# A change to a kernel

A Trainium2 kernel in raw Bass. Each change is traced through the code before it is run; then its result is given, and at the end why.

## The inputs

From the reference program:

~~~python
D_MODEL = 1024
BATCH = 1
SEQ = 512
DEPTH = 2
CHUNK = 64
N_A_LAYERS = DEPTH // 2
N_B_LAYERS = DEPTH - N_A_LAYERS
MLA_HEADS = 8
Q_LORA = 384
KV_LORA = 256
NOPE_DIM = 128
ROPE_DIM = 64
V_DIM = 128
ROPE_THETA = 10000.0
Q_BLOCK = 128
B_HEADS = 16
B_HEAD_DIM = 64
LEFT_CHUNKS = 8
BAND = (LEFT_CHUNKS + 1) * CHUNK
MAX_REL = 256
REL_TABLE = MAX_REL + CHUNK
D_FF = -(-8 * D_MODEL // (3 * 256)) * 256
EPS = 1e-6
DEPTH_2 = 1
N_HEADS = 8
HEAD_DIM = 64
N_KV_GROUPS = 2
HEADS_PER_GROUP = N_HEADS // N_KV_GROUPS
ATTN_WIDTH = N_HEADS * HEAD_DIM
KV_WIDTH = N_KV_GROUPS * HEAD_DIM
CMP_BLOCK = 32
CMP_STRIDE = 16
CMP_HIDDEN = 128
SEL_BLOCK = 64
SEL_TOP = 16
WINDOW = 512
Q_CHUNK = 64
FORCE_BONUS = 1.0e4
NEG_INF = -1.0e30
CONV_CH = 512
CONV_WIDTH = 31
FFN_DIM = 2816
FFN_CONV_WIDTH = 3
NORM_EPS = 1e-6
IN_SIZES = (ATTN_WIDTH, KV_WIDTH, KV_WIDTH, KV_WIDTH, KV_WIDTH, KV_WIDTH, KV_WIDTH,
            3 * N_HEADS, 2 * CONV_CH, 2 * D_MODEL)
N_IN = sum(IN_SIZES)
def setup_inputs(seed=0):
    out = dict(first_inputs(seed))
    for name, value in second_inputs(seed + 1).items():
        if name != "x":
            out[name + "_2"] = value
    return out
def setup_inputs(seed=0):
    import zlib
    import numpy as np
    out = dict(_drawn_inputs(seed))
    spreads = {}
    factors = {'norm1_g_2': 4.783,
     'cmp_pe_k_2': 8.0,
     'cmp_pe_v_2': 7.585,
     'cmp_k_w1_2': 5.377,
     'cmp_k_w2_2': 5.47,
     'conv_dw_b_2': 8.0,
     'conv_ln_g_2': 5.845,
     'conv_ln_b_2': 22.098,
     'norm2_g_2': 2.827,
     'ffn_dw_b_2': 7.447}
    for name, (base, spread) in spreads.items():
        noise = np.random.default_rng([zlib.crc32(name.encode()), seed]).standard_normal(out[name].shape)
        drawn = base * np.exp(spread * noise) if base else spread * noise
        out[name] = __import__('jax').numpy.asarray(drawn.astype(out[name].dtype))
    for name, factor in factors.items():
        out[name] = (out[name] * factor).astype(out[name].dtype)
    return out
~~~

## The kernel

This version passes the check below. Parts that the changes do not touch are left out, as marked.

~~~python
import numpy as np
import concourse.bass as bass
from concourse import mybir
from concourse.alu_op_type import AluOpType as ALU
F32 = mybir.dt.float32
F32R = mybir.dt.float32r
I32 = mybir.dt.int32
ACT = mybir.ActivationFunctionType
AX = mybir.AxisListType
P = 128
T = 512
D = 1024
KD = D // P
FF = 2816
KF = FF // P
# ... lines 16 to 22 left out
N_CMP, CMP_STRIDE, CMP_BLOCK = 31, 16, 32
# ... lines 24 to 27 left out
HUGE = 3.0e38
# ... lines 29 to 32 left out
    at = 0
# ... lines 34 to 45 left out
        for half in range(2):
# ... lines 47 to 66 left out
        for half in range(2):
# ... lines 68 to 99 left out
        for half in range(2):
# ... lines 101 to 115 left out
    at, where = 0, {}
# ... lines 117 to 131 left out
        at, n = CONST_AT[name]
# ... lines 133 to 141 left out
    end = np.arange(32) * CMP_STRIDE + CMP_BLOCK - 1
# ... lines 143 to 146 left out
    half = ROPE // 2
# ... lines 148 to 151 left out
class Signal:
    def __init__(self, nc, name, unit=1):
        self.sem, self.unit, self.value, self.after, self.known = nc.alloc_semaphore(name), unit, 0, {}, False
    def done(self, *keys):
        self.value += self.unit
        for key in keys:
            self.after[key] = self.value
        return self.sem, self.unit
    def at(self, key):
        return self.sem, self.after[key] if self.known else 1
    def again(self):
        self.value, self.known = 0, True
class Count:
    def wait_ge(self, sem, value):
        return self
    def then_inc(self, sem, value):
        return self
# ... lines 169 to 172 left out
def build(nc, x_in, pos_in, stream, gains_in, consts_in, rel_in, w1_in, out):
    n_units = weight_units(None)[0]
    KB = 1024
# ... lines 176 to 178 left out
    HH, HL = X + 16 * KB, X + 32 * KB
    WR = X + 48 * KB
    Y = WR + 24 * KB
    R = Y + 16 * KB
    C = R + 88 * KB
    x = sb("x", [P, KD, T], X)
    hh = sb("hh", [P, KD, T], HH, F32R)
    hl = sb("hl", [P, KD, T], HL, F32R)
# ... lines 187 to 190 left out
    fh = sb("fh", [P, KF, T], R, F32R)
    fl = sb("fl", [P, KF, T], R + 44 * KB, F32R)
    oh = sb("oh", [P, KD, T], R, F32R)
    ol = sb("ol", [P, KD, T], R + 16 * KB, F32R)
# ... lines 195 to 231 left out
    tmp = [sb(f"tmp{j}", [P, T], C + 2 * KB * j) for j in range(8)]
# ... lines 233 to 241 left out
    stat = sb("stat", [P, 64], C3)
# ... lines 243 to 250 left out
    bank = [nc.alloc_psum_tensor(f"bank{j}", [P, T], F32) for j in range(8)]
    def cc(name, a=0, n=None):
        o, w = CONST_AT[name]
        return cst[:, o + a:o + a + (w if n is None else n)]
    def gg(name, k=0, n=1):
        return gn[:, GAIN_AT[name][0] + k:GAIN_AT[name][0] + k + n]
    ident, ones = cc("ident"), cc("ones")
# ... lines 258 to 265 left out
    out_put = [Signal(nc, f"out_stored{j}", 16) for j in range(2)]
    w_hi, w_lo = Signal(nc, "weight_high"), Signal(nc, "weight_low")
    proj, summed = Signal(nc, "projected"), Signal(nc, "summed")
    scored, turned, mixed = Signal(nc, "scored"), Signal(nc, "transposed"), Signal(nc, "mixed")
    high, squared, expd = Signal(nc, "high_part"), Signal(nc, "squared"), Signal(nc, "exponent")
# ... lines 271 to 280 stand in the diff
    OWN_AT = {"F0": (72, 80, 64), "B": (0, 8, 16), "F1": (48, 56, 36, 40), "C": (0, 8, 16)}
    slot, before, last_in = [], [], {}
    for u in range(n_units):
# ... lines 284 to 314 left out
    def round_unit(e):
        u = turn["act"]
        turn["act"] += 1
        if u >= n_units:
            return
        e.wait_ge(*raw_in[u % 2].at(u))
        if before[u] is not None:
            e.wait_ge(*proj.at(("unit", before[u])))
        own_slot_free(e, u)
        e.activation(slot[u][0][:, :], raw[u % 2][:, :], ACT.Copy).then_inc(*w_hi.done(u))
# ... lines 325 to 333 left out
    def first_low_dve(e, u):
        e.wait_ge(*w_hi.at(u))
        e.tensor_tensor(slot[u][1][:, :], raw[u % 2][:, :], slot[u][0][:, :].bitcast(F32), ALU.subtract)\
            .then_inc(*first_low.done(u))
    def next_unit(e):
        u = turn["pe"]
# ... lines 340 to 350 stand in the diff
            if k in between:
                between[k]()
            mm = product(e, u, k, bank[bk][:, :], hb[:, k, :], lb[:, k, :], k == 0, k == ks - 1)
        mm.then_inc(*proj.done(key, ("unit", u)))
# ... lines 355 to 367 left out
    def dve_min(e, n, t, pb, st, bias, scale):
        b, c = SPOT[t]
        e.tensor_tensor_reduce(out=pb[:, PO[t]:PO[t] + W(t)], in0=bank[b][:, c:c + W(t)], in1=bias[:, T - W(t):T],
                               scale=-scale, scalar=HUGE, op0=ALU.add, op1=ALU.min,
# ... lines 372 to 386 left out
    def dve_normalise(e, n, pb, st, gate=None, order=ORDER, between=None):
# ... lines 388 to 419 left out
    def pe_times_v(e, n, vf, r0, r1, first=True, last=True):
# ... lines 421 to 440 left out
    def act_square(e, dst, src, key):
        e.activation(dst[:, :], src, ACT.Square).then_inc(*squared.done(key))
# ... lines 443 to 501 left out
        for _ in range(16):
# ... lines 503 to 618 left out
        e.tensor_scalar(stat[:, 44:48], stat[:, 32:36], EPS, None, ALU.mult).then_inc(*stats.done("eps"))
# ... lines 620 to 637 left out
    SCALE_A = float(NOPE + ROPE) ** -0.5
# ... lines 639 to 643 left out
    def rope_dve(e, key, src, dst, between=None):
# ... lines 645 to 761 left out
        for i, (at, w) in enumerate(((0, 512), (512, 512), (1024, 256))):
# ... lines 763 to 786 left out
        u, at = mla_unit_pe(e, 1, 0, (0,))
# ... lines 788 to 883 left out
    OUT_BANK = (5, 6) + tuple(m % 2 for m in range(2, KD))
    def out_blocks_pe(e, u, m, ks):
        for k in ks:
            mm = product(e, u, k, bank[OUT_BANK[m]][:, :], oh[:, k, :], ol[:, k, :], k == 0, k == KD - 1)
        return mm
    def fill_clock(e, n, bk):
        for _ in range(n):
            e.matmul(bank[bk][:, 0:P], ones, ident, start=True, stop=True)
    def token_sums_pe(e, bk, src, first, last, w=P):
        for t in range(QT):
            mm = e.matmul(bank[bk][:, t * w:(t + 1) * w], src[:, t * P:(t + 1) * P], ones[:, 0:w], start=first and t == 0,
                          stop=last and t == QT - 1, skip_group_check=True)
        return mm
    def wide_sums(bk):
        return bank[bk][:, :].rearrange("p (t c) -> p t c", c=P)[:, :, 0]
    def spread_tokens_pe(e, bk, key, col):
        e.wait_ge(*stats.at((key, "tokens")))
        for t in range(QT):
            mm = e.matmul(bank[bk][:, t * P:(t + 1) * P], stat[:, col + t:col + t + 1].to_broadcast([P, P]), ident,
                          start=True, stop=True)
        mm.then_inc(*summed.done((key, "inverse")))
    def add_square(e, key, m, through):
        e.wait_ge(*squared.at((key, m)))
        if m > 1:
            e.wait_ge(*formed.at((key, "sq", m - 1)))
        e.tensor_tensor(tmp[7][:, :], tmp[7][:, :], through[m % len(through)][:, :], ALU.add).then_inc(*formed.done((key, "sq", m)))
    def square_tile(e, key, m, src, through):
# ... lines 911 to 935 stand in the diff
        out_blocks_pe(e, u, n, range(ahead))
# ... lines 937 to 951 stand in the diff
                round_unit(e)
            if m in ((1, 2, 3) if key == "oA" else (1,)):
                round_unit(e)
            e.wait_ge(*evicted.at((key, m)))
            square_tile(e, key, m, y[:, m, :], bank[2:4])
            if m == 2:
                root_table_act(e, key)
# ... lines 959 to 1007 stand in the diff
        token_sums_pe(e, 6, tmp[7], True, True).then_inc(*summed.done((key, KD - 1)))
        of_low(KD - 1, 0)
        of_low(KD - 1, 1)
    def project_and_root_pe(e, bk, hb, lb, out_key, key):
        u = next_unit(e)
        for k in range(KD):
            if k == 1:
# ... lines 1015 to 1032 stand in the diff
        e.wait_ge(*summed.at((key, KD - 1)))
        e.activation(stat[:, 16:20], wide_sums(6), ACT.Sqrt, scale=1.0 / D, bias=cc("eps"))\
            .then_inc(*made.done((key, "root")))
        round_unit(e)
        e.wait_ge(*summed.at((key, "inverse")))
# ... lines 1038 to 1065 stand in the diff
        e.wait_ge(*made.at((key, "root")))
        e.reciprocal(stat[:, 16:20], stat[:, 16:20]).then_inc(*stats.done((key, "tokens")))
        if between:
            e.wait_ge(*stats.at((key, "tokens")))
# ... lines 1070 to 1072 left out
    def ffn_pe(e, key, conv):
# ... lines 1074 to 1086 left out
        for half in range(2):
            for kk in range(KF // 2 - (LAST_UNITS if conv and half else 0)):
                u = next_unit(e)
                if (half, kk) == (0, 0):
                    e.wait_ge(*low.at((key, KF - 2)))
# ... lines 1092 to 1103 stand in the diff
                if not end:
# ... lines 1105 to 1115 stand in the diff
    LAST_WITH = ((1, 1, 3, 3), (1, 1, 2, 3))
    def half_sums_pe(e, key, half):
        e.wait_ge(*formed.at((key, "sq", KD - 2, half)))
# ... lines 1119 to 1132 left out
        bk, col = LAST_SPOT[half][m]
        return bank[bk][:, col:col + T // 2]
    def last_units_pe(e, key):
        def part(u, i, r, m, half, last):
            c, kk = HALVES[half], begin + 2 * i + r
# ... lines 1138 to 1142 left out
        for half in range(2):
# ... lines 1144 to 1157 left out
    def last_squares_act(e, key):
        for half, c in enumerate(HALVES):
            for m in range(4, KD):
                e.wait_ge(*evicted.at((key, "down", m, half)))
                act_square(e, tmp[0 if m == KD - 1 else m - 3][:, c], x[:, m, c], (key, m, half))
                if (half, m) == (1, 6):
                    half_root_act(e, key, 0)
        half_root_act(e, key, 1)
# ... lines 1166 to 1176 left out
        e.tensor_tensor(x[:, m, c], last_spot(m - 4, half), x[:, m, c], ALU.add).then_inc(*evicted.done((key, "down", m, half)))
# ... lines 1178 to 1186 left out
        e.tensor_tensor(tmp[7][:, c], tmp[7][:, c], tmp[m - 3][:, c], ALU.add).then_inc(*formed.done((key, "sq", m, half)))
# ... lines 1188 to 1197 left out
    def last_dve(e, key):
        for m in range(4, KD):
            e.wait_ge(*proj.at((key, "down", m)))
            e.tensor_tensor(x[:, m, :], bank[m][:, :], x[:, m, :], ALU.add).then_inc(*evicted.done((key, "most", m)))
        for m in range(4, KD):
            last_evict_dve(e, key, m, 0)
        for m in range(4, KD):
            last_evict_dve(e, key, m, 1)
        half_inverse_dve(e, key, 0)
        half_out_dve(e, key, 0, range(4))
        half_inverse_dve(e, key, 1)
        half_out_dve(e, key, 0, range(4, KD))
        half_out_dve(e, key, 1, range(KD))
# ... lines 1211 to 1215 left out
    def ffn_act(e, key, conv):
        for j in range(KF):
            if j >= (1 if conv else 3):
                round_unit(e)
            if conv:
                for r, part in enumerate(("gate", "up")):
# ... lines 1222 to 1226 left out
                    e.activation(bank[4 + r][:, :], tmp[2 + r][:, :], ACT.Identity, scale=gg("fdw", (r * KF + j) * 3 + 2),
                                 bias=gg("fdwb", r * KF + j)).then_inc(*made.done((key, part, j)))
# ... lines 1229 to 1235 left out
        for half in range(2):
            if half:
                root_table_act(e, (key, "down"))
            for kk in range(KF // 2 - (half if conv else 2 * half)):
# ... lines 1240 to 1259 stand in the diff
            for r, part in enumerate(("gate", "up")):
                e.wait_ge(*proj.at((key, part, j)))
                if j and not conv:
                    e.wait_ge(*(low.at((key, j - 1)) if r else formed.at((key, "product", j - 1))))
# ... lines 1264 to 1278 left out
            else:
                e.wait_ge(*evicted.at((key, "up", j)))
            e.tensor_tensor(u[:, :], (bank[5] if conv else u)[:, :], g[:, :], ALU.mult).then_inc(*formed.done((key, "product", j)))
            e.wait_ge(*formed.at((key, "product", j)))
            e.tensor_scalar(fh[:, j, :], u[:, :], 1.0, None, ALU.mult).then_inc(*formed.done((key, "high", j)))
# ... lines 1284 to 1306 stand in the diff
    TURNED_IN = ((0, 1, 4), (2, 3, 7))
    PT_AT = {0: 0, 1: 512, 3: 896, 2: 1024}
    def pair_scores_pe(e, n, qf, kf):
# ... lines 1310 to 1315 left out
    def pair_mins_dve(e, n, h, pb, bias, scale, order=ORDER):
        st = 16 * h
        for t in order:
            bk, c = PAIR_SPOT[h, t]
            e.wait_ge(*scored.at((n, h, bk)))
            e.tensor_tensor_reduce(out=pb[:, PO[t]:PO[t] + W(t)], in0=bank[bk][:, c:c + W(t)], in1=bias[:, T - W(t):T],
                                   scale=-scale, scalar=HUGE, op0=ALU.add, op1=ALU.min,
# ... lines 1323 to 1354 left out
    def b_mins_dve(e, p, h):
        e.wait_ge(*bias_got[h].at(p))
        corner = biasB[h][0:CHUNK, T - CHUNK:T]
        e.tensor_scalar(corner, corner, 0.0, MASKED, ALU.mult, ALU.add).then_inc(*formed.done(("B", p, h, "mask")))
        e.wait_ge(*formed.at(("B", p, h, "mask")))
# ... lines 1360 to 1366 stand in the diff
            e.matmul(bk[:, :], hh[:, k, t * P:(t + 1) * P], w[:, (k % 2) * T:(k % 2 + 1) * T],
                     start=k == 0 and w is slot[u][0], stop=False, skip_group_check=True)
    def values_low_pe(e, u, g, k, t):
# ... lines 1370 to 1383 stand in the diff
                token_sums_pe(e, 6, tmp[7], True, True).then_inc(*summed.done(("j1", KD - 1)))
            e.wait_ge(*low.at(("j1", k)))
            for t in range(QT):
                mm = values_low_pe(e, u, 0, k, t)
# ... lines 1388 to 1391 left out
        for k in range(KD):
            if k % 2 == 0:
                u = next_unit(e)
            if k == 1:
# ... lines 1396 to 1402 stand in the diff
                    mm.then_inc(*proj.done(("vt", 1, t)))
            if k % 2:
                mm.then_inc(*(proj.done(("vt", 1, QT - 1), ("unit", u)) if k == KD - 1 else proj.done(("unit", u))))
        e.wait_ge(*evicted.at(("vt", 0, QT - 1)))
        project(e, 5, hh, hl, ("kB", 0))
# ... lines 1408 to 1414 stand in the diff
            e.activation(h2h[:, k, :], x[:, k, :], ACT.Copy, scale=gg("pre1", k)).then_inc(*high.done(("j1", "second", k)))
            if k in (1, 4, 6):
                round_unit(e)
        for _ in range(2):
            round_unit(e)
    def values_dve(e, g):
        for t in range(QT):
            e.wait_ge(*proj.at(("vt", g, t)))
# ... lines 1423 to 1429 stand in the diff
        for bk, dst, key in ((5, kB[0], ("kB", 0)), (1, qB[0], ("qB", 0))):
            e.wait_ge(*proj.at(key))
            dve_scale(e, bk, rs[0], dst[:, :], key)
# ... lines 1433 to 1474 left out
    def b_dve(e):
        b_first_dve(e)
        for p in range(PAIRS_B):
# ... lines 1478 to 1486 left out
            e.wait_ge(*mixed.at(("B", p)))
            e.tensor_scalar(oh[:, p, :], bank[7][:, :], 1.0, None, ALU.mult).then_inc(*formed.done(("B", p, "high")))
# ... lines 1489 to 1495 stand in the diff
                project(e, 0, hh, hl, ("za", c))
                e.wait_ge(*evicted.at(("zg", c - 1)))
                project(e, 1, hh, hl, ("zg", c))
# ... lines 1499 to 1540 left out
    def compress_pe(e, s):
# ... lines 1542 to 1544 left out
        sums = bank[2 + s][:, 0:66].rearrange("p (g n) -> p g n", g=2)
# ... lines 1546 to 1550 left out
    def compress_act(e, s):
        e.wait_ge(*evicted.at(("pe", s)))
        e.activation(hid[s][:, 0:2 * N_CMP].rearrange("p (g n) -> p g n", g=2),
                     bank[2 + s][:, 0:66].rearrange("p (g n) -> p g n", g=2)[:, :, 1:32], ACT.Gelu_apprx_tanh,
                     bias=stat[:, 60 + s:61 + s]).then_inc(*made.done(("hid", s)))
    def compress_dve(e, s):
# ... lines 1557 to 1559 left out
        e.tensor_tensor(stat[:, 60 + s:61 + s], stat[:, 60 + s:61 + s], bank[2 + s][:, 32:33], ALU.add).then_inc(*evicted.done(("pe", s)))
    def compress_positions_dve(e, s):
        for col, n in ((0, 0), (33, 8)):
# ... lines 1563 to 1569 stand in the diff
        conv_sigmoid_act(e, 0)
        gate_act(e, 0)
# ... lines 1572 to 1654 left out
        e.tensor_tensor(gsig[:, i, :], bank[bk][:, :], rs[0][:, :], ALU.mult).then_inc(*evicted.done(("gate", i)))
# ... lines 1656 to 1661 left out
    def conv_in_dve(e, c):
        e.wait_ge(*proj.at(("za", c)))
        dve_scale(e, 0, rs[0], tmp[2][:, :], ("za", c))
        e.wait_ge(*proj.at(("zg", c)))
        dve_scale(e, 1, rs[0], tmp[3][:, :], ("zg", c))
    def conv_product_dve(e, c):
# ... lines 1668 to 1674 stand in the diff
            e.memset(zpad[j][:, 0:TAPS - 1], 0.0).then_inc(*formed.done(("zero", j)))
        conv_in_dve(e, 0)
# ... lines 1677 to 1694 left out
            e.tensor_tensor(zc[:, c, :], tmp[4][:, :], into[1][:, :], ALU.add).then_inc(*formed.done(("conv", c)))
# ... lines 1696 to 1712 left out
            e.tensor_tensor(zc[:, c, :], zc[:, c, :], rs[2][:, :], ALU.mult).then_inc(*formed.done(("unit", c)))
# ... lines 1714 to 1799 left out
        gate = gtok[:, :, 6 * p:6 * p + 6].rearrange("p t (e b) -> p t e b", b=3)[:, :, :, 0]
# ... lines 1801 to 1994 left out
    def sync_program(e):
        x_v = x_in.rearrange("(k p) t -> p k t", p=P)
        e.dma_start(raw[0][:, :], stream[0, :, :]).then_inc(*raw_in[0].done(0))
        for i, k in enumerate(X_PIECES):
            if i == 3:
                e.dma_start(raw[1][:, :], stream[1, :, :]).then_inc(*raw_in[1].done(1))
            last = (X_PIECES + (KD,))[i + 1]
# ... lines 2002 to 2006 left out
    def tensor_program(e):
        latents_pe(e)
# ... lines 2009 to 2020 stand in the diff
        ffn_pe(e, "F2", True)
    def scalar_program(e):
# ... lines 2023 to 2033 stand in the diff
        ffn_act(e, "F2", True)
        store_half(e, 1)
# ... lines 2036 to 2050 left out
        turn.update(pe=0, act=0, turn_pe=0, turn_act=0)
# ... lines 2052 to 2076 left out
def kernel(**inputs):
# ... lines 2078 to 2112 left out
    args = [nc.dram_tensor(n, v.shape, mybir.dt.from_np(v.dtype), kind="ExternalInput").ap() for n, v in arrays.items()]
    args.append(nc.dram_tensor("out", (D, T), F32, kind="ExternalOutput").ap())
# ... lines 2115 to 2117 left out
~~~

## The check

Each version is built for the chip and then run in the instruction-level simulator with its race detector on. The run must end, and the outputs must be finite and agree with the reference within bounds. A version can fail by a data race, a semaphore race, a deadlock, NaN or inf, wrong values, a read of memory that it has not written, or a refusal by the build. The simulator fills memory that was never written with NaN and refuses most reads of bytes that still belong to an earlier tile.

## Change 1, to the kernel above

~~~diff
--- before.py
+++ after.py
@@ -271,10 +271,11 @@
     spread, made = Signal(nc, "transposed_copied"), Signal(nc, "function_applied")
     evicted, low, stats = Signal(nc, "evicted"), Signal(nc, "low_part"), Signal(nc, "statistic")
     first_low, z_low = Signal(nc, "first_weight_low"), Signal(nc, "conv_branch_low")
+    copied = Signal(nc, "y_copied")
     normed, joined, formed = Signal(nc, "normalised"), Signal(nc, "joined"), Signal(nc, "vector_formed")
     every = raw_in + x_got + bias_got + w1_got + [
         gains_got, consts_got, later_gains_got, later_consts_got, first_low, z_low, pos_got, mask_got, rel_got, rel_put, bias_put, w_hi, w_lo, proj, summed, scored,
-        *out_put, turned, mixed, high, squared, expd, spread, made, evicted, low, stats, normed, joined, formed]
+        *out_put, turned, mixed, high, squared, expd, spread, made, evicted, low, stats, normed, joined, formed, copied]
     X_PIECES = (0, 1, 2, 4, 6)
     turn = {}
     FIRST = {"F0": 26, "B": 92, "F1": 124, "C": 190}
@@ -340,11 +341,11 @@
         turn["pe"] += 1
         low_done(e, u)
         return u
-    def product(e, u, blk, o, h, l, first, last):
+    def product(e, u, blk, o, h, l, first, last, skip=False):
         wh, wl = (w[:, blk * P:(blk + 1) * P] for w in slot[u])
-        e.matmul(o, wh, h, start=first, stop=False)
-        e.matmul(o, wh, l, start=False, stop=False)
-        return e.matmul(o, wl, h, start=False, stop=last)
+        e.matmul(o, wh, h, start=first, stop=False, skip_group_check=skip)
+        e.matmul(o, wh, l, start=False, stop=False, skip_group_check=skip)
+        return e.matmul(o, wl, h, start=False, stop=last, skip_group_check=skip)
     def project(e, bk, hb, lb, key, ks=KD, between={}):
         u = next_unit(e)
         for k in range(ks):
@@ -911,25 +912,43 @@
         if m > len(through):
             e.wait_ge(*formed.at((key, "sq", m - len(through))))
         act_square(e, through[m % len(through)] if m else tmp[7], src, (key, m))
-    def first_sums_pe(e, key, sums):
-        e.wait_ge(*formed.at((key, "sq", KD - 2)))
-        token_sums_pe(e, sums, tmp[7], True, False)
-    def token_root_pe(e, key, spare, sums, ahead):
-        fill_clock(e, ahead, spare)
-        e.wait_ge(*squared.at((key, KD - 1)))
-        token_sums_pe(e, sums, tmp[0], False, True).then_inc(*summed.done((key, "tokens")))
-        fill_clock(e, 3, spare)
-        spread_tokens_pe(e, 7, key, 12)
-        fill_clock(e, 10, spare)
+    ROOT_AT = {"oA": (7, 6), "oB": (7, 6), ("F0", "down"): (3, 4), ("F1", "down"): (3, 4)}
+    AHEAD = {"j0": 2, "j1": 3, "j2": 2, "j3": 3}
+    def tiles_of(half):
+        return 2 * half, 2 * half + 1
+    def root_sums_pe(e, key, half):
+        bk = bank[ROOT_AT[key][half]]
+        e.wait_ge(*formed.at((key, "sq", KD - 2, half) if (key, "sq", KD - 2, half) in formed.after else (key, "sq", KD - 2)))
+        for t in tiles_of(half):
+            e.matmul(bk[:, t * P:(t + 1) * P], tmp[7][:, t * P:(t + 1) * P], ones, start=t == 2 * half, stop=False, skip_group_check=True)
+        e.wait_ge(*squared.at((key, KD - 1, half)))
+        for t in tiles_of(half):
+            mm = e.matmul(bk[:, t * P:(t + 1) * P], tmp[0][:, t * P:(t + 1) * P], ones, start=False, stop=t == 2 * half + 1, skip_group_check=True)
+        mm.then_inc(*summed.done((key, "tokens", half)))
+    def root_spread_pe(e, key, half):
+        e.wait_ge(*stats.at((key, "tokens", half)))
+        for t in tiles_of(half):
+            mm = e.matmul(bank[ROOT_AT[key][0]][:, t * P:(t + 1) * P], stat[:, 12 + t:13 + t].to_broadcast([P, P]), ident,
+                          start=True, stop=True)
+        mm.then_inc(*summed.done((key, "inverse", half)))
+    def root_half_act(e, key, half):
+        c = slice(2 * half, 2 * half + 2)
+        e.wait_ge(*summed.at((key, "tokens", half)))
+        e.activation(stat[:, 12 + 2 * half:14 + 2 * half], wide_sums(ROOT_AT[key][half])[:, c], ACT.Sqrt, scale=1.0 / D, bias=cc("eps"))\
+            .then_inc(*made.done((key, "root", half)))
+    def root_half_dve(e, key, half):
+        c = slice(12 + 2 * half, 14 + 2 * half)
+        e.wait_ge(*made.at((key, "root", half)))
+        e.reciprocal(stat[:, c], stat[:, c]).then_inc(*stats.done((key, "tokens", half)))
     def root_table_act(e, key):
         e.activation(stat[:, 28:29], cc("eps"), ACT.Sqrt).then_inc(*made.done((key, "table")))
-    def token_root_act(e, key, sums):
-        e.wait_ge(*summed.at((key, "tokens")))
-        e.activation(stat[:, 12:16], wide_sums(sums), ACT.Sqrt, scale=1.0 / D, bias=cc("eps"))\
-            .then_inc(*made.done((key, "root")))
-    def token_root_dve(e, key):
-        e.wait_ge(*made.at((key, "root")))
-        e.reciprocal(stat[:, 12:16], stat[:, 12:16]).then_inc(*stats.done((key, "tokens")))
+    HALVES = (slice(0, T // 2), slice(T // 2, T))
+    LAST_BANK = (4, 5)
+    def last_out_blocks_pe(e, u, half, ks):
+        c = HALVES[half]
+        for k in ks:
+            mm = product(e, u, k, bank[LAST_BANK[half]][:, c], oh[:, k, c], ol[:, k, c], k == 0, k == KD - 1)
+        return mm
     def out_pe(e, key, begun, ahead):
         n = len(begun)
         u = next_unit(e)
@@ -937,15 +956,17 @@
         e.wait_ge(*low.at(("A", NA - 1, 1) if key == "oA" else ("B", PAIRS_B - 1)))
         for m, (um, done) in enumerate(begun + [(u, ahead)]):
             out_blocks_pe(e, um, m, range(done, KD)).then_inc(*proj.done((key, m), ("unit", um)))
-        for m in range(n + 1, KD):
+        for m in range(n + 1, KD - 1):
             u = next_unit(e)
             if m >= 4:
                 e.wait_ge(*evicted.at((key, m - 2)))
-            if m == KD - 1:
-                out_blocks_pe(e, u, m, range(5))
-                first_sums_pe(e, key, 7)
-            out_blocks_pe(e, u, m, range(5 if m == KD - 1 else 0, KD)).then_inc(*proj.done((key, m), ("unit", u)))
-        token_root_pe(e, key, 6, 7, 3)
+            out_blocks_pe(e, u, m, range(KD)).then_inc(*proj.done((key, m), ("unit", u)))
+        u = next_unit(e)
+        last_out_blocks_pe(e, u, 0, range(KD)).then_inc(*proj.done((key, KD - 1, 0)))
+        root_sums_pe(e, key, 0)
+        last_out_blocks_pe(e, u, 1, range(3))
+        root_spread_pe(e, key, 0)
+        last_out_blocks_pe(e, u, 1, range(3, KD)).then_inc(*proj.done((key, KD - 1, 1), ("unit", u)))
     def out_act(e, key):
         for m in range(KD - 1):
             if m < KD - 2:
@@ -959,49 +980,79 @@
         round_unit(e)
         if key == "oB":
             round_unit(e)
-        e.wait_ge(*proj.at((key, KD - 1)))
-        act_square(e, tmp[0], bank[(KD - 1) % 2][:, :], (key, KD - 1))
-        token_root_act(e, key, 7)
+        last_square_act(e, key, 0)
+        root_half_act(e, key, 0)
+    def last_square_act(e, key, half):
+        c = HALVES[half]
+        e.wait_ge(*proj.at((key, KD - 1, half)))
+        e.activation(tmp[0][:, c], bank[LAST_BANK[half]][:, c], ACT.Square).then_inc(*squared.done((key, KD - 1, half)))
+    def last_out_dve(e, key, half):
+        c = HALVES[half]
+        e.wait_ge(*squared.at((key, KD - 1, half)))
+        e.tensor_copy(y[:, KD - 1, c], bank[LAST_BANK[half]][:, c]).then_inc(*evicted.done((key, KD - 1, half)))
     def out_dve(e, key):
-        for m in range(KD):
-            if m == KD - 1:
+        for m in range(KD - 1):
+            e.wait_ge(*proj.at((key, m)))
+            e.tensor_copy(y[:, m, :], bank[OUT_BANK[m]][:, :]).then_inc(*evicted.done((key, m)))
+            if m >= 2:
                 add_square(e, key, m - 1, bank[2:4])
-            e.wait_ge(*(squared.at((key, m)) if m == KD - 1 else proj.at((key, m))))
-            e.tensor_copy(y[:, m, :], bank[OUT_BANK[m]][:, :]).then_inc(*evicted.done((key, m)))
-            if 2 <= m < KD - 1:
-                add_square(e, key, m - 1, bank[2:4])
-        token_root_dve(e, key)
-    HALVES = (slice(0, T // 2), slice(T // 2, T))
-    def join_pe(e, key, outs):
+        add_square(e, key, KD - 2, bank[2:4])
+        last_out_dve(e, key, 0)
+        root_half_dve(e, key, 0)
+    def join_free_pe(e, before, bk):
+        if bk == 5:
+            e.wait_ge(*copied.at((before, 5, 1)))
+        else:
+            e.wait_ge(*formed.at((before, "sq", 4 + bk, 1)))
+    def join_pe(e, key, outs, before):
         us = [next_unit(e) for _ in outs]
-        def of_high(k, i, half=None):
+        n = AHEAD[key]
+        every = range(len(outs))
+        def of_high(k, i, c=slice(0, T)):
             bk, out_key = outs[i]
             wh, wl = (w[:, k * P:(k + 1) * P] for w in slot[us[i]])
-            if k == 0 and half is not None:
-                e.wait_ge(*high.at((key, "half", half)))
-                for w in (wh, wl):
-                    e.matmul(bank[bk][:, HALVES[half]], w, hh[:, k, HALVES[half]], start=w is wh and half == 0, stop=False, skip_group_check=True)
-                return
-            e.wait_ge(*high.at((key, k)))
-            e.matmul(bank[bk][:, :], wh, hh[:, k, :], start=k == 0, stop=False, skip_group_check=True)
-            e.matmul(bank[bk][:, :], wl, hh[:, k, :], start=False, stop=False, skip_group_check=True)
-        def of_low(k, i):
+            e.matmul(bank[bk][:, c], wh, hh[:, k, c], start=k == 0 and c.start == 0, stop=False, skip_group_check=True)
+            e.matmul(bank[bk][:, c], wl, hh[:, k, c], start=False, stop=False, skip_group_check=True)
+        def of_low(k, i, c=slice(0, T)):
             bk, out_key = outs[i]
-            e.wait_ge(*low.at((key, k)))
-            mm = e.matmul(bank[bk][:, :], slot[us[i]][0][:, k * P:(k + 1) * P], hl[:, k, :],
+            mm = e.matmul(bank[bk][:, c], slot[us[i]][0][:, k * P:(k + 1) * P], hl[:, k, c],
                           start=False, stop=k == KD - 1, skip_group_check=True)
             if k == KD - 1:
                 mm.then_inc(*proj.done(out_key, ("unit", us[i])))
-        for half in range(2):
-            for i in range(len(outs)):
-                of_high(0, i, half)
-        for k in range(KD):
-            for i in range(len(outs)):
-                if k:
-                    of_high(k, i)
+        def half_high(k, half):
+            e.wait_ge(*high.at((key, "half", k, half)))
+            for i in every:
+                if (k, half) == (0, 0) and len(before) == 2 and before[1] == "down":
+                    join_free_pe(e, before, outs[i][0])
+                of_high(k, i, HALVES[half])
+        def half_low(k, half):
+            e.wait_ge(*low.at((key, "half", k, half)))
+            for i in every:
+                of_low(k, i, HALVES[half])
+        half_high(0, 0)
+        root_sums_pe(e, before, 1)
+        half_low(0, 0)
+        half_high(1, 0)
+        e.wait_ge(*formed.at((key, "scaled", n - 1, 0)))
+        root_spread_pe(e, before, 1)
+        half_low(1, 0)
+        if n == 3:
+            half_high(2, 0)
+            half_low(2, 0)
+        half_high(0, 1)
+        for k in range(1, n):
+            half_high(k, 1)
+            half_low(k - 1, 1)
+        half_low(n - 1, 1)
+        for k in range(n, KD):
+            e.wait_ge(*high.at((key, k)))
+            for i in every:
+                of_high(k, i)
             if k < KD - 1:
-                for i in range(len(outs)):
+                e.wait_ge(*low.at((key, k)))
+                for i in every:
                     of_low(k, i)
+        e.wait_ge(*low.at((key, KD - 1)))
         of_low(KD - 1, 2)
         of_low(KD - 1, 3)
         e.wait_ge(*formed.at((key, "sq", KD - 1)))
@@ -1015,18 +1066,32 @@
                 spread_tokens_pe(e, 6, key, 16)
             mm = product(e, u, k, bank[bk][:, :], hb[:, k, :], lb[:, k, :], k == 0, k == KD - 1)
         mm.then_inc(*proj.done(out_key, ("unit", u)))
-    def join_act(e, key, gain, through, both=True):
+    def join_high_act(e, key, gain, k, half):
+        c = HALVES[half]
+        e.wait_ge(*joined.at((key, "half", k, half)))
+        e.activation(hh[:, k, c], x[:, k, c], ACT.Copy, scale=gg(gain, k))\
+            .then_inc(*(high.done((key, "half", k, 1), (key, k)) if half else high.done((key, "half", k, 0))))
+    def join_act(e, key, before, gain, through, both=True):
+        n = AHEAD[key]
+        join_high_act(e, key, gain, 0, 0)
+        if before in ("oA", "oB"):
+            last_square_act(e, before, 1)
+        else:
+            down_last_act(e, before)
+        join_high_act(e, key, gain, 1, 0)
+        root_half_act(e, before, 1)
+        for k in range(2, n):
+            join_high_act(e, key, gain, k, 0)
+        for k in range(n):
+            join_high_act(e, key, gain, k, 1)
         for k in range(KD):
-            if k == 0:
-                for half in range(2):
-                    e.wait_ge(*joined.at((key, "half", half)))
-                    e.activation(hh[:, k, HALVES[half]], x[:, k, HALVES[half]], ACT.Copy, scale=gg(gain, k))\
-                        .then_inc(*(high.done((key, "half", 1), (key, 0)) if half else high.done((key, "half", 0))))
-            else:
+            if k >= n:
                 e.wait_ge(*joined.at((key, k)))
                 e.activation(hh[:, k, :], x[:, k, :], ACT.Copy, scale=gg(gain, k)).then_inc(*high.done((key, k)))
+            if k == 1 and before in ("oA", "oB"):
+                e.wait_ge(*evicted.at((before, KD - 1, 1)))
             square_tile(e, key, k, x[:, k, :], through)
-            if k == 1 and key in ("j0", "j2"):
+            if k == 1:
                 round_unit(e)
         join_root_act(e, key, both)
     def join_root_act(e, key, both=True):
@@ -1038,28 +1103,53 @@
         e.activation(rs[0][:, :], bank[6][:, :], ACT.Copy).then_inc(*made.done((key, "inv")))
         if both:
             round_unit(e)
-    def join_tile(e, key, post, k):
-        tb = 2 + k % 4
-        if k == 0:
-            for half, r in enumerate(HALVES):
-                e.tensor_tensor(tmp[tb][:, r], y[:, k, r], bank[7][:, r], ALU.mult).then_inc(*formed.done((key, "scaled", k, half)))
-                e.wait_ge(*formed.at((key, "scaled", k, half)))
-                e.scalar_tensor_tensor(x[:, k, r], tmp[tb][:, r], gg(post, k), x[:, k, r], ALU.mult, ALU.add)\
-                    .then_inc(*(joined.done((key, "half", 1), (key, 0)) if half else joined.done((key, "half", 0))))
-            return
-        e.tensor_tensor(tmp[tb][:, :], y[:, k, :], bank[7][:, :], ALU.mult).then_inc(*formed.done((key, "scaled", k)))
+    def join_tile(e, key, before, post, k):
+        tb, r = 2 + k % 4, bank[ROOT_AT[before][0]]
+        e.tensor_tensor(tmp[tb][:, :], y[:, k, :], r[:, :], ALU.mult).then_inc(*formed.done((key, "scaled", k)))
         e.wait_ge(*formed.at((key, "scaled", k)))
         e.scalar_tensor_tensor(x[:, k, :], tmp[tb][:, :], gg(post, k), x[:, k, :], ALU.mult, ALU.add)\
             .then_inc(*joined.done((key, k)))
+    def join_half_tile(e, key, before, post, k, half):
+        tb, r, c = 2 + k % 4, bank[ROOT_AT[before][0]], HALVES[half]
+        e.tensor_tensor(tmp[tb][:, c], y[:, k, c], r[:, c], ALU.mult).then_inc(*formed.done((key, "scaled", k, half)))
+        e.wait_ge(*formed.at((key, "scaled", k, half)))
+        e.scalar_tensor_tensor(x[:, k, c], tmp[tb][:, c], gg(post, k), x[:, k, c], ALU.mult, ALU.add)\
+            .then_inc(*(joined.done((key, "half", k, 1), (key, k)) if half else joined.done((key, "half", k, 0))))
+    def join_half_low(e, key, gain, k, half):
+        c = HALVES[half]
+        e.wait_ge(*high.at((key, "half", k, half)))
+        e.scalar_tensor_tensor(hl[:, k, c], x[:, k, c], gg(gain, k), hh[:, k, c].bitcast(F32), ALU.mult, ALU.subtract)\
+            .then_inc(*(low.done((key, "half", k, 1), (key, k)) if half else low.done((key, "half", k, 0))))
     def join_dve(e, key, before, post, gain, through, between=None):
-        e.wait_ge(*summed.at((before, "inverse")))
-        join_tile(e, key, post, 0)
-        for k in range(KD):
+        n = AHEAD[key]
+        e.wait_ge(*summed.at((before, "inverse", 0)))
+        join_half_tile(e, key, before, post, 0, 0)
+        if before not in ("oA", "oB"):
+            down_add_dve(e, before, 5, 1)
+            down_add_dve(e, before, 6, 1)
+        join_half_tile(e, key, before, post, 1, 0)
+        join_half_low(e, key, gain, 0, 0)
+        if before in ("oA", "oB"):
+            last_out_dve(e, before, 1)
+        join_half_low(e, key, gain, 1, 0)
+        root_half_dve(e, before, 1)
+        for k in range(2, n):
+            join_half_tile(e, key, before, post, k, 0)
+            join_half_low(e, key, gain, k, 0)
+        e.wait_ge(*summed.at((before, "inverse", 1)))
+        join_half_tile(e, key, before, post, 0, 1)
+        for k in range(1, n):
+            join_half_tile(e, key, before, post, k, 1)
+            join_half_low(e, key, gain, k - 1, 1)
+        join_half_low(e, key, gain, n - 1, 1)
+        for k in range(1, n - 1):
+            add_square(e, key, k, through)
+        join_tile(e, key, before, post, n)
+        for k in range(n, KD):
             if k + 1 < KD:
-                join_tile(e, key, post, k + 1)
+                join_tile(e, key, before, post, k + 1)
             dve_low(e, hl[:, k, :], x[:, k, :], gg(gain, k), hh[:, k, :], (key, k))
-            if k >= 2:
-                add_square(e, key, k - 1, through)
+            add_square(e, key, k - 1, through)
         add_square(e, key, KD - 1, through)
         join_root_dve(e, key, between)
     def join_root_dve(e, key, between=None):
@@ -1092,12 +1182,15 @@
                 if (half, kk) == (0, KF // 2 - 1):
                     e.wait_ge(*low.at((key, KF - 1)))
                 end = kk == KF // 2 - 1 - (LAST_UNITS if conv and half else 0)
+                if end and half and not conv:
+                    last_down_pe(e, key, u)
+                    return
                 for r, m in ([(r, m) for m in range(4) for r in range(2)] if end
                              else [(r, m) for r in range(2) for m in (2, 3, 0, 1)]):
                     if kk == 0 and r == 0 and half == 0:
                         e.wait_ge(*evicted.at((key, ("gate", "up")[m % 2], KF - 1 if m < 2 else KF - 2)))
                     mm = product(e, u, 4 * r + m, bank[4 * half + m][:, :], fh[:, 2 * kk + r, :], fl[:, 2 * kk + r, :],
-                                 kk == 0 and r == 0, end and r == 1)
+                                 kk == 0 and r == 0, r == 1 and (end or half == 1 and not conv and kk == KF // 2 - 2))
                     if end and r == 1:
                         mm.then_inc(*(proj.done((key, "down", 4 * half + m), ("unit", u)) if m == 3
                                       else proj.done((key, "down", 4 * half + m))))
@@ -1105,11 +1198,61 @@
                     mm.then_inc(*proj.done(("unit", u)))
         if conv:
             last_units_pe(e, key)
-            return
-        e.wait_ge(*evicted.at((key, "down", 0)))
-        fill_clock(e, 3, 0)
-        first_sums_pe(e, (key, "down"), 6)
-        token_root_pe(e, (key, "down"), 0, 6, 1)
+    def last_down_pe(e, key, u):
+        d = (key, "down")
+        for half, c in enumerate(HALVES):
+            for m in range(4, KD):
+                if half:
+                    e.wait_ge(*evicted.at((d, m, 0)))
+                for r in range(2):
+                    mm = product(e, u, 4 * r + m - 4, bank[m][:, c], fh[:, KF - 2 + r, c], fl[:, KF - 2 + r, c], False, r == 1, True)
+                mm.then_inc(*(proj.done((d, m, half), ("unit", u)) if half and m == KD - 1 else proj.done((d, m, half))))
+                if half and m == 4:
+                    root_sums_pe(e, d, 0)
+                if half and m == 5:
+                    root_spread_pe(e, d, 0)
+    def down_square_act(e, d, m, half):
+        c = HALVES[half]
+        e.wait_ge(*proj.at((d, m, half)))
+        e.activation((bank[m - 4] if m < KD - 1 else tmp[0])[:, c], bank[m][:, c], ACT.Square).then_inc(*squared.done((d, m, half)))
+    def down_copy_act(e, d, m):
+        c = HALVES[1]
+        e.activation(y[:, m, c], bank[m][:, c], ACT.Copy).then_inc(*copied.done((d, m, 1)))
+    def down_tail_act(e, d):
+        e.wait_ge(*formed.at((d, "sq", 3)))
+        for m in range(4, KD):
+            down_square_act(e, d, m, 0)
+        down_square_act(e, d, 4, 1)
+        down_copy_act(e, d, 4)
+        root_half_act(e, d, 0)
+        round_unit(e)
+        for m in (5, 6):
+            down_square_act(e, d, m, 1)
+            if m == 5:
+                down_copy_act(e, d, m)
+    def down_last_act(e, d):
+        down_square_act(e, d, KD - 1, 1)
+        down_copy_act(e, d, 6)
+        down_copy_act(e, d, KD - 1)
+    def down_evict_dve(e, d, m):
+        c = HALVES[0]
+        e.wait_ge(*squared.at((d, m, 0)))
+        e.tensor_copy(y[:, m, c], bank[m][:, c]).then_inc(*evicted.done((d, m, 0)))
+    def down_add_dve(e, d, m, half):
+        c = HALVES[half]
+        e.wait_ge(*squared.at((d, m, half)))
+        e.wait_ge(*formed.at((d, "sq", m - 1, half) if m > 4 else (d, "sq", 3)))
+        e.tensor_tensor(tmp[7][:, c], tmp[7][:, c], bank[m - 4][:, c], ALU.add).then_inc(*formed.done((d, "sq", m, half)))
+    def down_tail_dve(e, d):
+        down_evict_dve(e, d, 4)
+        down_add_dve(e, d, 4, 0)
+        down_evict_dve(e, d, 5)
+        down_add_dve(e, d, 5, 0)
+        down_add_dve(e, d, 6, 0)
+        down_evict_dve(e, d, 6)
+        down_evict_dve(e, d, 7)
+        down_add_dve(e, d, 4, 1)
+        root_half_dve(e, d, 0)
     LAST_UNITS = 1
     ROOT_BANK = (6, 7)
     LAST_SPOT = (((0, 0), (0, 256), (1, 0), (1, 256)), ((2, 0), (2, 256), (3, 0), (4, 0)))
@@ -1240,20 +1383,15 @@
                 round_unit(e)
                 if half and kk in (4, 5, 6) and not conv:
                     round_unit(e)
-            if half and conv:
-                last_squares_act(e, key)
+            if half:
+                if conv:
+                    last_squares_act(e, key)
+                else:
+                    down_tail_act(e, (key, "down"))
                 return
             for m in range(4):
-                mi = 4 * half + m
-                if mi < KD - 1:
-                    e.wait_ge(*evicted.at((key, "down", mi)))
-                    square_tile(e, (key, "down"), mi, (x if conv else y)[:, mi, :], bank)
-                if mi == 4:
-                    round_unit(e)
-        e.wait_ge(*proj.at((key, "down", KD - 1)))
-        act_square(e, tmp[0], bank[KD - 1][:, :], ((key, "down"), KD - 1))
-        round_unit(e)
-        token_root_act(e, (key, "down"), 6)
+                e.wait_ge(*evicted.at((key, "down", m)))
+                square_tile(e, (key, "down"), m, (x if conv else y)[:, m, :], bank)
     def ffn_dve(e, key, conv):
         for j in range(KF):
             b0 = 2 - 2 * (j % 2)
@@ -1284,23 +1422,21 @@
             e.wait_ge(*formed.at((key, "high", j)))
             e.tensor_tensor(fl[:, j, :], u[:, :], fh[:, j, :].bitcast(F32), ALU.subtract).then_inc(*low.done((key, j)))
         for half in range(2):
-            if half and conv:
-                last_dve(e, key)
+            if half:
+                if conv:
+                    last_dve(e, key)
+                else:
+                    down_tail_dve(e, (key, "down"))
                 return
             for m in range(4):
-                mi = 4 * half + m
-                if mi == KD - 1:
-                    add_square(e, (key, "down"), mi - 1, bank)
-                e.wait_ge(*(squared.at(((key, "down"), mi)) if mi == KD - 1 else proj.at((key, "down", mi))))
+                e.wait_ge(*proj.at((key, "down", m)))
                 if conv:
-                    e.tensor_tensor(x[:, mi, :], bank[mi][:, :], x[:, mi, :], ALU.add).then_inc(*evicted.done((key, "down", mi)))
+                    e.tensor_tensor(x[:, m, :], bank[m][:, :], x[:, m, :], ALU.add).then_inc(*evicted.done((key, "down", m)))
                 else:
-                    e.tensor_copy(y[:, mi, :], bank[mi][:, :]).then_inc(*evicted.done((key, "down", mi)))
-                if 2 <= mi < KD - 1 and m:
-                    add_square(e, (key, "down"), mi - 1, bank)
-            if half == 0:
-                add_square(e, (key, "down"), 3, bank)
-        token_root_dve(e, (key, "down"))
+                    e.tensor_copy(y[:, m, :], bank[m][:, :]).then_inc(*evicted.done((key, "down", m)))
+                if m >= 2:
+                    add_square(e, (key, "down"), m - 1, bank)
+            add_square(e, (key, "down"), 3, bank)
     PAIR_SPOT = {(0, 0): (0, 0), (0, 2): (0, P), (0, 1): (4, 0), (0, 3): (1, 0),
                  (1, 0): (2, 0), (1, 2): (2, P), (1, 1): (6, 0), (1, 3): (3, 0)}
     TURNED = (((0, 0),), ((1, 0), (3, 384)), ((2, 0),))
@@ -1360,7 +1496,7 @@
         if p:
             e.wait_ge(*turned.at((("B", p - 1), h, 2)))
         pair_mins_dve(e, ("B", p), h, probsB[h], biasB[h], SCALE_B)
-    V_BANK = ((0, 1, 3, 5), (2, 4, 7, 0))
+    V_BANK = ((5, 0, 1, 2), (3, 4, 7, 0))
     def values_high_pe(e, u, g, k, t):
         bk = bank[V_BANK[g][t]]
         for w in slot[u]:
@@ -1370,14 +1506,40 @@
         return e.matmul(bank[V_BANK[g][t]][:, :], hl[:, k, t * P:(t + 1) * P], slot[u][0][:, (k % 2) * T:(k % 2 + 1) * T],
                         start=False, stop=k == KD - 1, skip_group_check=True)
     def b_first_pe(e):
-        for k in range(KD):
-            if k % 2 == 0:
-                u = next_unit(e)
+        n, before = AHEAD["j1"], ("F0", "down")
+        us = [next_unit(e) for _ in range(2)]
+        def half_high(k, half):
+            e.wait_ge(*high.at(("j1", "half", k, half)))
+            for t in tiles_of(half):
+                if k == 0:
+                    join_free_pe(e, before, V_BANK[0][t])
+                values_high_pe(e, us[k // 2], 0, k, t)
+        def half_low(k, half):
+            e.wait_ge(*low.at(("j1", "half", k, half)))
+            for t in tiles_of(half):
+                mm = values_low_pe(e, us[k // 2], 0, k, t)
+            if k == 1 and half:
+                mm.then_inc(*proj.done(("unit", us[0])))
+        half_high(0, 0)
+        root_sums_pe(e, before, 1)
+        half_low(0, 0)
+        half_high(1, 0)
+        e.wait_ge(*formed.at(("j1", "scaled", n - 1, 0)))
+        root_spread_pe(e, before, 1)
+        half_low(1, 0)
+        half_high(2, 0)
+        half_low(2, 0)
+        half_high(0, 1)
+        for k in range(1, n):
+            half_high(k, 1)
+            half_low(k - 1, 1)
+        half_low(n - 1, 1)
+        for k in range(n, KD):
+            if k // 2 == len(us):
+                us.append(next_unit(e))
+            u = us[k // 2]
+            e.wait_ge(*high.at(("j1", k)))
             for t in range(QT):
-                if k:
-                    e.wait_ge(*high.at(("j1", k)))
-                else:
-                    e.wait_ge(*high.at(("j1", "half", t // 2)))
                 values_high_pe(e, u, 0, k, t)
             if k == KD - 1:
                 e.wait_ge(*formed.at(("j1", "sq", KD - 1)))
@@ -1396,7 +1558,7 @@
                 spread_tokens_pe(e, 6, "j1", 16)
             for t in range(QT):
                 if k == 0 and t == QT - 1:
-                    e.wait_ge(*evicted.at(("vt", 0, 0)))
+                    e.wait_ge(*evicted.at(("vt", 0, 1)))
                 values_high_pe(e, u, 1, k, t)
                 mm = values_low_pe(e, u, 1, k, t)
                 if k == KD - 1 and t < QT - 1:
@@ -1408,7 +1570,7 @@
         e.wait_ge(*low.at(("j1", "second", KD - 1)))
         project(e, 1, h2h, h2l, ("qB", 0))
     def b_first_act(e):
-        join_act(e, "j1", "kvsrc", (bank[2], bank[4]))
+        join_act(e, "j1", ("F0", "down"), "kvsrc", (bank[4], bank[7]))
         load_bias(e, 0, 0)
         load_bias(e, 0, 1)
         for k in range(KD):
@@ -1423,7 +1585,7 @@
             e.tensor_scalar(vB[g][:, t, :], bank[V_BANK[g][t]][:, :], stat[:, 16 + t:17 + t], None, ALU.mult)\
                 .then_inc(*evicted.done(("vt", g, t)))
     def b_first_dve(e):
-        join_dve(e, "j1", ("F0", "down"), "fpost0", "kvsrc", (bank[2], bank[4]), lambda: values_dve(e, 0))
+        join_dve(e, "j1", ("F0", "down"), "fpost0", "kvsrc", (bank[4], bank[7]), lambda: values_dve(e, 0))
         for k in range(KD):
             dve_low(e, h2l[:, k, :], x[:, k, :], gg("pre1", k), h2h[:, k, :], ("j1", "second", k))
         values_dve(e, 1)
@@ -1489,7 +1651,7 @@
             e.wait_ge(*formed.at(("B", p, "high")))
             e.tensor_tensor(ol[:, p, :], bank[7][:, :], oh[:, p, :].bitcast(F32), ALU.subtract).then_inc(*low.done(("B", p)))
     def c_first_pe(e):
-        join_pe(e, "j3", ((5, "g"), (0, ("za", 0)), (1, ("zg", 0)), (2, ("gate", 0))))
+        join_pe(e, "j3", ((5, "g"), (0, ("za", 0)), (1, ("zg", 0)), (2, ("gate", 0))), ("F1", "down"))
         for c, gates in enumerate(GATES_AFTER):
             if c:
                 e.wait_ge(*evicted.at(("za", c - 1)))
@@ -1563,7 +1725,7 @@
             e.tensor_copy(kp[s][:, :, :, col], gg(("pek", "pev")[s], n, 8).unsqueeze(1).to_broadcast([P, 2, 8]))\
                 .then_inc(*formed.done(("kp", s, n)))
     def c_first_act(e):
-        join_act(e, "j3", "norm1", bank[3:5])
+        join_act(e, "j3", ("F1", "down"), "norm1", (bank[4], bank[7]))
         e.wait_ge(*proj.at(("unit", FIRST["C"] + 1)))
         for s in range(2):
             e.dma_start(w1[s][:, :, :], w1_in[s]).then_inc(*w1_got[s].done(0))
@@ -1668,7 +1830,7 @@
         e.wait_ge(*made.at(("zg", c)))
         e.tensor_tensor(zpad[c % 2][:, TAPS - 1:TAPS - 1 + T], tmp[2][:, :], tmp[3][:, :], ALU.mult).then_inc(*formed.done(("z", c)))
     def c_first_dve(e):
-        join_dve(e, "j3", ("F1", "down"), "fpost1", "norm1", bank[3:5])
+        join_dve(e, "j3", ("F1", "down"), "fpost1", "norm1", (bank[4], bank[7]))
         e.wait_ge(*proj.at("g"))
         dve_scale(e, 5, rs[0], tmp[7][:, :], "g")
         for j in range(2):
@@ -2009,12 +2171,12 @@
         u = mla_pe(e)
         out_pe(e, "oA", [(u, 6)], 3)
         join_pe(e, "j0", ((2, ("F0", "gate", 0)), (3, ("F0", "up", 0)), (0, ("F0", "gate", 1)),
-                          (1, ("F0", "up", 1))))
+                          (1, ("F0", "up", 1))), "oA")
         ffn_pe(e, "F0", False)
         u, u1 = b_pe(e)
         out_pe(e, "oB", [(u, 7), (u1, 7)], 3)
         join_pe(e, "j2", ((2, ("F1", "gate", 0)), (3, ("F1", "up", 0)), (0, ("F1", "gate", 1)),
-                          (1, ("F1", "up", 1))))
+                          (1, ("F1", "up", 1))), "oB")
         ffn_pe(e, "F1", False)
         c_pe(e)
         merge_pe(e)
@@ -2023,11 +2185,11 @@
         latents_act(e)
         mla_act(e)
         out_act(e, "oA")
-        join_act(e, "j0", "fpre0", bank[4:6])
+        join_act(e, "j0", "oA", "fpre0", bank[4:6])
         ffn_act(e, "F0", False)
         b_act(e)
         out_act(e, "oB")
-        join_act(e, "j2", "fpre1", bank[4:6])
+        join_act(e, "j2", "oB", "fpre1", bank[4:6])
         ffn_act(e, "F1", False)
         c_act(e)
         merge_act(e)
~~~

### Trace

1. The hunks in order.
 - Signals: adds `copied` and lists it in `every`.
 - `product`: gains `skip`.
 - Root helpers: `ROOT_AT` is (7,6) for oA/oB and (3,4) for the downs. The sums, spread, Sqrt and reciprocal now run per half; stat columns 12:16.
 - `out_pe`/`out_act`/`out_dve`: tile 7 goes as halves into banks 4 and 5.
 - `join_*`: the first 2 or 3 k tiles run by halves; `join_free_pe` is added.
 - `ffn_pe`: `last_down_pe`, and `down_*` helpers for ACT and DVE.
 - `ffn_act`/`ffn_dve`: the second half calls the tails.
 - `V_BANK` becomes ((5,0,1,2),(3,4,7,0)); the through banks for j1 and j3 become (4,7).
 - Call sites pass `before`.

2. Signals. `copied` is incremented only by ACT. In the first pass `at` returns 1 without a lookup, and in the second pass `after` is full. So the `in formed.after` test in `root_sums_pe` selects `(d,"sq",6,half)` for the downs and `("oA","sq",6)` for oA in the second pass.

3. `out_pe`, banks 4 and 5. `OUT_BANK` gives m=0 to bank 5, m=1 to bank 6, and 2..6 to 0,1,0,1,0. Before m=6, PE waits `evicted((key,4))`, which follows tile 0's copy on the same DVE queue, so bank 5 is free. Half 0 goes to bank 4, whose attention readers lie before the `low` wait at the start of `out_pe`. ACT squares bank 4, then DVE copies it after `squared`; PE meanwhile writes bank 5. These accesses are ordered.

4. Root for oA. Sums of half 0 go to bank 7 columns 0:256, Sqrt reads them, and the spread into the same columns waits for `stats`. The half 1 sums go to bank 6. Does the half 1 spread into bank 7 meet DVE reading columns 0:256 of it? PE waits `formed.at((key,"scaled",n-1,0))`, the last half 0 read, and the next DVE read waits `("inverse",1)`. That closes it for n=2 and n=3.

5. Does that wait form a cycle for n=3? `scaled(2,0)` follows `root_half_dve(before,1)` on DVE, which needs the ACT root, which needs `root_sums_pe(before,1)`. PE issues those sums before the wait, and their inputs come from DVE `down_add_dve` 5 and 6, placed before, and ACT `down_last_act`, also before. No cycle.

6. `of_high` bits. k=0, half 0: the high part has start=True and clears the bank; the low part adds. k=0, half 1 has start=False with clear bits, so it overwrites and then adds, as the Trainium skill's PSUM page states for an accumulation without a first flag. For k=3..7 full width adds. Each block gets its three products once: `half_low(k-1,1)` for k=1,2, then `half_low(2,1)`.

7. Join through banks. j0: square 1 writes bank 5, after `evicted((before,7,1))`; square 2 writes bank 4, read earlier. Square 0 overwrites tmp[7], which PE used for the half 1 sums; ACT already waited for `summed tokens 1`. j1/j3: square 1 writes bank 7, last read by ACT's own copy and by DVE's half 0 copy, which precedes the half 0 root. Square 2 writes bank 4 after ACT's own root read.

8. `join_tile` reads y[:,4..7] half 1, written by ACT copies with no `copied` wait. Who orders this? `join_half_low(1,0)` on DVE waits `high half 1 0`, which ACT issues after `down_last_act`, hence after all four copies. ACT is strict FIFO by the TensorE page of the Trainium skill. Closed for m=4..7, read later with n=3.

9. `last_down_pe`. Penultimate kk ends with stop=True in banks 4..7; then start=False adds by halves, units' last blocks r=0,1. Half 1 of bank m waits `evicted((d,m,0))`, itself after `squared((d,m,0))`, so PE does not write under either reader. `("unit",u)` is incremented at m=7, half 1. Root sums of half 0 go to bank 3, after `sq 6,0`, which follows `sq 3`, the last read of bank 3.

10. Squares into banks 0..2. ACT writes bank 0 columns 256:512 in `down_square_act(e,d,4,1)` after `proj((d,4,1))`. DVE reads bank 0 columns 0:256 in `down_add_dve(e,d,4,0)`, which follows `down_evict_dve(4)`. Is the add before the square? PE waits only for `evicted((d,4,0))`, so no semaphore covers the add. The bytes are disjoint but the bank and quadrants are shared. In time, PE must still run six matmuls of 256 columns for m=4 half 1, after finishing half 0 for m=5,6,7, while the add starts right after the evict. Overlap is remote, yet the Trainium skill's PSUM page counts disjoint columns of one bank as a collision. For m=5 and 6, `root_half_act(d,0)` needs `summed tokens 0`, hence `sq 6,0`, and orders both. Only m=4 remains open, by bank and not by byte.

11. Root sums of half 1 write bank 4 columns 256:512. `formed sq 6,1` follows `squared(6,1)`, which ACT issues after `down_copy_act(4)`; DVE's half 0 read was earlier. Closed.

12. `join_free_pe`. Bank 5 waits `copied((before,5,1))`; banks 0,1,2 wait `sq 4,5,6` half 1, matching squares m-4. DVE reaches adds 5 and 6 after `join_half_tile(0,0)` without PE needing more. Good for j3 and for `V_BANK[0]`.

13. `V_BANK[1]`: bank 3 is the spread read by `join_tile`; banks 4 and 7 held squares. PE waits `sq 7` at k=7 before group 1. t=3 uses bank 0, waiting `evicted(("vt",0,1))`, tile 1 of group 0, which indeed sits in bank 0. `kB` in bank 5 waits the last eviction.

14. Weight rounds. The old down had two in the second half's tail; the new one has one, with the other moved to k==1 of j1/j3. PE needs four units before j3's root sums. The old tail's last round followed the last projection, like a ring slot freed by the last unit; three own slots and the ring appear to leave five. Exact counts in the gate loop are in omitted lines, so this remains a small doubt.

15. Legality: new ACT copies and squares write fp32 to PSUM or SBUF; DVE adds take one PSUM input each. The half-tile multiplies take y in SBUF and one bank. These hold.

16. Weighing: byte races close everywhere traced. The riskiest access is the bank 0 pair of step 10, unordered by semaphore but disjoint in bytes and, through the PE chain of `evicted((d,4,0))` and six matmuls, far apart in time. Next is the unit count. A pass is the forecast; a bank conflict is the likeliest failure.

Verdict before the run: it passes the check (chance of passing: 64 in 100).

### Result

The version failed with a data race.

~~~text
PsumBankConflict: PSUM bank conflict (core 0): Activation WRITE(bank0) and the earlier DVE READ(bank0) both use PSUM bank 0, partitions 0-31, and nothing orders them: the earlier instruction is DVE instruction #384 and engine Activation is only synchronized with DVE instructions through #383.
Prior Instruction I-14570 : DVE TensorTensor wait:S[vector_formed]>=117 out=[dt.float32@tmp7_131_set:[[512, 128], [1, 256]]] in=[dt.float32@tmp7_131_set:[[512, 128], [1, 256]], dt.float32@bank0_set:[[512, 128], [1, 256]]] op=AluOpType.add  update:S[vector_formed]++1
Current Instruction I-11992 : ACT Activation wait:S[projected]>=116 out=[dt.float32@bank0_set+256:[[512, 128], [1, 256]]] in=[dt.float32@bank4_set+256:[[512, 128], [1, 256]], 0, 1, 0] func=ActivationFunctionType.Square  update:S[squared]++1
~~~

## Trying a fix

Step 10 found this pair. `down_add_dve(e, d, 4, 0)` is the prior TensorTensor, DVE #384; the Square of `down_square_act(e, d, 4, 1)` waits only for projected 116, which covers DVE through #383. Its write of bank0 must also wait for that add.

~~~diff
--- before.py
+++ after.py
@@ -1223,4 +1223,5 @@
         for m in range(4, KD):
             down_square_act(e, d, m, 0)
+        e.wait_ge(*formed.at((d, "sq", 4, 0)))
         down_square_act(e, d, 4, 1)
         down_copy_act(e, d, 4)
~~~

The wait puts the half 1 square behind the DVE read of bank 0. The add needs only `squared((d,4,0))` and earlier DVE work, all before the wait on ACT, so no cycle forms. Tiles 5 and 6 are already ordered through the half 0 root. The stop came early in the kernel: the value banks, the later joins and the moved `round_unit`, whose ring depends on left-out lines, may still hide a fault. Chance of passing: 72 in 100.

The patched version passed the check.

The run confirms the wait: the patched version passed the check in the simulator and was not run on a chip. The patch cures the fault. It gives up the freedom of ACT to square tile 4, half 1, and to do the copy behind it, while DVE still adds half 0. Tiles 5 and 6 need no such line. The passing run also clears the forecast's worry about a hidden fault in the value banks, the later joins or the moved `round_unit`.

## Why change 1 failed

The Trainium skill's PSUM page decides the case: ScalarE and VectorE accesses to one bank × quadrant collide even at disjoint columns, with wrong reads and error 1004. Before the change `square_tile` wrote each of these squares once, full width, into a bank of its own. A chip is harmed if the two accesses overlap in time; whether they do was not run.

The trace in hindsight. Step 10 found the exact pair, writing "no semaphore covers the add" and "Only m=4 remains open, by bank and not by byte". Step 16 then discounted it as "disjoint in bytes" and "far apart in time" and forecast a pass. It let elapsed time stand for order. The stated check lists a data race, and step 10 itself cited the rule on disjoint columns, so an open bank pair should have decided the forecast.

The time margin was overstated too. Step 10 counts PE "finishing half 0 for m=5,6,7", but that work does not wait for the evict and may be done before it. Only the six matmuls of tile 4, half 1, must follow the evict.

The small doubt about unit counts in step 14 did not show: the patched version keeps those rounds and passed.

To carry over. When a full-width PSUM tile is split into column halves in the same bank and quadrants, check that semaphore waits, directly or through a chain, order one engine's accesses to one half against another engine's accesses to the other half. Either order will do. Disjoint columns do not order them, and neither do intervening matmuls before which PE has not waited, directly or through a chain, for the earlier access.
